# A change to a kernel

A Trainium2 kernel in raw Bass. Each change is traced through the code before it is run; then its result is given, and at the end why.

## The inputs

From the reference program:

~~~python
D_MODEL = 1024
BATCH = 1
SEQ = 512
DEPTH = 2
HEAD_DIM = 64
NSA_HEADS = 8
NSA_KV_HEADS = 2
NSA_GROUP = NSA_HEADS // NSA_KV_HEADS
SB_HEADS = 8
CMP_BLOCK = 32
CMP_STRIDE = 16
SLC_BLOCK = 64
SLC_TOPK = 16
WINDOW = 512
WIN_QBLOCK = 128
SLC_QCHUNK = 64
SB_QBLOCK = 128
D_FF = 2816
CONV_WIDTH = 3
ROPE_THETA = 10000.0
RMS_EPS = 1e-6
NEG_INF = -1e30
FORCE_BONUS = 1e4
NSA_WIDTH = NSA_HEADS * HEAD_DIM
KV_WIDTH = NSA_KV_HEADS * HEAD_DIM
SB_WIDTH = SB_HEADS * HEAD_DIM
IN_SPLITS = (NSA_WIDTH, 6 * KV_WIDTH, 3 * NSA_HEADS, 3 * SB_WIDTH, 2 * D_MODEL)
IN_WIDTH = sum(IN_SPLITS)
DEPTH_2 = 1
NA_HEADS = 8
NA_WIDTH = NA_HEADS * HEAD_DIM
NA_ROWS = 8
NA_COLS = 16
GRID_W = 64
DIL_PAIRS = ((128, 1), (512, 4), (2048, 16))
NB_GROUPS = len(DIL_PAIRS)
NB_HEADS_PER_GROUP = 4
NB_HEADS = NB_GROUPS * NB_HEADS_PER_GROUP
NB_WIDTH = NB_HEADS * HEAD_DIM
ALIBI_MAX_EXP = 8.0
LOCAL_QBLOCK = 64
N_IN = 3 * NA_WIDTH + 3 * NB_WIDTH + 2 * D_MODEL
NORM_EPS = 1e-6
def setup_inputs(seed=0):
    out = dict(first_inputs(seed))
    for name, value in second_inputs(seed + 1).items():
        if name != "x":
            out[name + "_2"] = value
    return out
def setup_inputs(seed=0):
    import zlib
    import numpy as np
    out = dict(_drawn_inputs(seed))
    spreads = {}
    factors = {'ck_pe': 28.492,
     'ck_b1': 48.519,
     'cv_pe': 4.859,
     'cv_b1': 7.888,
     'conv_b': 4.051,
     'g_post_ffn': 3.237,
     'ffn1_pre_g_2': 3.345,
     'ffn1_post_g_2': 4.931,
     'na_rpb_2': 2.773,
     'mix_post_g_2': 2.782,
     'ffn2_pre_g_2': 3.945,
     'ffn2_post_g_2': 5.8}
    for name, (base, spread) in spreads.items():
        noise = np.random.default_rng([zlib.crc32(name.encode()), seed]).standard_normal(out[name].shape)
        drawn = base * np.exp(spread * noise) if base else spread * noise
        out[name] = jnp.asarray(drawn.astype(out[name].dtype))
    for name, factor in factors.items():
        out[name] = (out[name] * factor).astype(out[name].dtype)
    return out
~~~

## The kernel

This version passes the check below. Parts that the changes do not touch are left out, as marked.

~~~python
import concourse.bass as bass
from concourse import mybir
from contextlib import ExitStack
import numpy as np
P = 128
T = 512
D = 1024
KT = D // P
TT = T // P
HD = 64
FF = 2816
FT = FF // P
FH = FT // 2
DEPTH = 2
# ... lines 15 to 19 left out
QSCALE = HD ** -0.5
# ... lines 21 to 23 left out
VL = UL // 2
UNITS = DEPTH * UL + 103
TAB_DMAS = 64
# ... lines 27 to 36 left out
ORDER = (1, 4, 4)
BAND = 48
TOEP = 16 * BAND
WIN = 2 * P
NA_KIND, NA_COL, NA_V = (0, 1, 1, 2), (0, 8, 24, 32), ((0, 1), (4, 5), (5, 6), (2, 3))
V_COL = (0, 16, 32, 48, 8, 24, 40)
# ... lines 43 to 56 left out
        to, (at, n) = (c, CONST_COLS[name]) if name in CONST_COLS else (c2, CONST2_COLS[name])
# ... lines 58 to 86 left out
def build(nc, A, consts, consts2, toep, out):
# ... lines 88 to 92 left out
    with ctx:
        def sem(name):
            return ctx.enter_context(nc.semaphore(name))
        def keep(name, shape, dt=f32):
            return ctx.enter_context(nc.sbuf_tensor(name, shape, dt))
# ... lines 98 to 113 left out
        whi = keep("whi", [P, 2, 2048], f32r)
        wlo = keep("wlo", [P, 2, 2048], f32r)
        sq = keep("sq", [P, 2, T])
        acc = keep("acc", [P, T])
# ... lines 118 to 123 stand in the diff
        ident = C("ident")
        class Region:
            def __enter__(self):
                self.stack = ExitStack()
                self.stack.__enter__()
                return self
            def get(self, name, shape, dt=f32):
                return self.stack.enter_context(nc.sbuf_tensor(name, shape, dt))
            def __exit__(self, *a):
                self.stack.__exit__(*a)
        hh = keep("hh", [P, KT, T], f32r)
        with Region() as r:
            gp_d = r.get("gp_d", [P, D])
        hl = keep("hl", [P, KT, T], f32r)
        with Region() as r:
# ... lines 139 to 201 left out
        with Region() as r:
            with Region() as q:
                a2hi = q.get("a2hi", [P, FT, T], f32r)
                a2lo = q.get("a2lo", [P, FT, T], f32r)
            with Region() as q:
# ... lines 207 to 209 left out
            with Region() as q:
                gp_2 = q.get("gp_2", [P, D])
            with Region() as q:
                cst2 = q.get("cst2", [P, CONST2_N])
                tab = q.get("tab", [P, 8, 8, BAND])
                with Region() as n:
                    bqT = n.get("bqT", [P, 3, 2, T])
                    bkT = n.get("bkT", [P, 3, 2, T])
# ... lines 218 to 227 stand in the diff
                    xg_2 = n.get("xg_2", [P, XG, D])
                oahi = q.get("oahi", [P, 4, T], f32r)
                oalo = q.get("oalo", [P, 4, T], f32r)
                with Region() as n:
                    ob = n.get("ob", [P, 6, T])
                with Region() as n:
                    av = n.get("av", [P, 7, 8 * HD])
# ... lines 235 to 252 stand in the diff
                        astat = m.get("astat", [P, 3, 32])
                with Region() as n:
                    y2hi = n.get("y2hi", [P, KT, T], f32r)
                    y2lo = n.get("y2lo", [P, KT, T], f32r)
                    ga2 = n.get("ga2", [P, T])
                    gb2 = n.get("gb2", [P, T])
        def C2(name):
            at, n = CONST2_COLS[name]
            return cst2[:, at:at + n]
        pair = [ctx.enter_context(nc.psum_tensor(f"pair{i}", [P, 2, 512], f32)) for i in range(4)]
        bank = [pair[i // 2][:, i % 2, :] for i in range(8)]
# ... lines 264 to 268 left out
        tile_done = sem("tile_done")
        dve_read = sem("dve_read")
# ... lines 271 to 284 left out
        S = type("Named", (), SEMS)
# ... lines 286 to 293 left out
        DIL = [(0, t, i, (i,)) for t in range(2) for i in range(TT)] + [(g, t, 2 * u, (2 * u, 2 * u + 1)) for g in (1, 2) for t in range(2) for u in range(2)]
        ND, DIL_END = len(DIL), (4, 8, 10, 12, 14, 16)
        DIL_UNITS = [(DEPTH * VL + u // 2, u % 2) for u in range(34, 43)]
        NA_UNITS = [(DEPTH * VL + u // 2, u % 2) for u in range(43, 49)]
# ... lines 298 to 307 left out
        def _(sp):
# ... lines 309 to 320 left out
            def rows(W, c, ks, s):
                k0, k1 = ks
# ... lines 323 to 357 left out
            for l in range(DEPTH):
                v0 = l * VL
                W = w_in[l]
# ... lines 361 to 404 left out
            W = w_in2[0]
# ... lines 406 to 457 left out
        def _(act):
            def upper(v, s, first=False):
                act.wait_ge(w_loaded[s], 32 * (v + 1))
                if not first:
                    act.wait_ge(tile_done, 4 * v + 2 * s - 2)
                act.activation(whi[:, s, :], raw[:, s, :], ACT.Copy).then_inc(hi_ready, 1)
            def tile(v, s, mt):
                act.wait_ge(tile_done, 4 * v + 2 * s + mt + 1)
# ... lines 466 to 563 left out
            with act.Fori(0, DEPTH) as l:
# ... lines 565 to 567 left out
                def turned(v, s, mt, scale):
# ... lines 569 to 572 left out
                    for qd in range(4):
                        to = 32 * (qd ^ 1)
# ... lines 575 to 671 left out
                for n in range(SBN):
# ... lines 673 to 678 left out
                    act.activation(sW[:, n % 3, :, 0:w], pair[n % 3][:, :, 0:w], ACT.Exp).then_inc(S.w_ready, 1)
# ... lines 680 to 686 left out
                with act.Fori(0, FH) as i:
                    for s in range(2):
                        v = v0 + 16 + i
                        f = 2 * i + s
                        for mt, dst in ((0, tg), (1, tu)):
# ... lines 692 to 696 left out
                            act.activation(dst[:, 0], bank[2 * s + mt][:, :], ACT.Identity,
                                           bias=convc[:, bass.ds(at + 132, 1)], scale=convc[:, bass.ds(at + 88, 1)]).then_inc(S.aff_done, 1)
# ... lines 699 to 701 left out
                        act.activation(a1hi[:, bass.ds(f, 1)].rearrange("p o t -> p (o t)"), tu[:, 1], ACT.Copy).then_inc(S.act_hi_done, 1)
# ... lines 703 to 708 left out
            def ffn2(u0, f0):
                with act.Fori(0, FH) as i:
                    for q in range(2):
# ... lines 712 to 718 left out
                        act.activation(a2hi[:, bass.ds(2 * i + q, 1)].rearrange("p o t -> p (o t)"), tu[:, 1], ACT.Copy).then_inc(S.act_hi_done, 1)
            ffn2(0, DEPTH * FT)
            by_tokens(v2 + 11, 0, len(DOWN_PARTS), 2 * DEPTH)
            def dil_exp(a):
                g, t, i, tiles = DIL[a]
                n = WIN // len(tiles) if g else WIN
                act.wait_ge(S.dil_biased, a + 1)
# ... lines 726 to 731 left out
            for u in range(9):
                g, c = u // 3, u % 3
                dil = ORDER[g]
                v, s = DIL_UNITS[u]
                tile(v, s, 0)
                if c < 2:
                    act.activation((bqT, bkT)[c][:, g, 0].rearrange("p (r l) -> p r l", r=dil),
                                   bank[2 * s][:, :].rearrange("p (l r) -> p r l", r=dil), ACT.Copy,
                                   scale=QSCALE if c == 0 else 1.0).then_inc(S.bqk_act, 1)
                else:
                    to = bv0[:, 0:2] if g == 0 else bv[:, g - 1, 0:2]
                    act.activation(to, bank[2 * s][:, :].rearrange("p (i c) -> p i c", i=2), ACT.Copy).then_inc(S.bqk_act, 1)
# ... lines 744 to 746 left out
                if u == 0:
                    act.wait_ge(S.const2_in, 16)
                    for h in range(4):
                        act.activation(dtab0[:, h], C2("dist0"), ACT.Copy, scale=-SLOPES[h])
                if u == 1:
                    for h in range(8):
                        o = act.activation(dtab[:, h], C2(f"dist{1 + h // 4}"), ACT.Copy, scale=-SLOPES[4 + h])
                    o.then_inc(S.dtab_set, 1)
                if u == 4:
                    act.wait_ge(S.bqk_dve, 3)
                    act.activation(bv0[0:HD, 4:7], bv0[HD:P, 0:3], ACT.Copy).then_inc(S.bqk_act, 1)
            def dil_copy(a):
# ... lines 759 to 761 left out
                act.activation(bPT[:, a % 2], bank[4 + a % 2][:, :].rearrange("p (h c) -> p h c", h=2), ACT.Copy).then_inc(S.dil_copied, 1)
            def back_in_order(u):
                dil = ORDER[u // 2]
# ... lines 765 to 779 stand in the diff
            def na_exp(a):
                act.wait_ge(S.na_biased, a + 1)
                for hf in range(2):
                    o = act.activation(aP[:, a % 3, hf], aP[:, a % 3, hf], ACT.Exp, scale=-1.0,
                                       bias=astat[:, 0, 2 * a + hf:2 * a + hf + 1], accum_out=astat[:, 1, 2 * a + hf:2 * a + hf + 1])
                o.then_inc(S.na_exp, 1)
# ... lines 786 to 825 stand in the diff
                    act.wait_ge(S.na_pv, a - 1)
                act.activation(aPT[:, a % 2], bank[4 + a % 2][:, :].rearrange("p (h c) -> p h c", h=2), ACT.Copy).then_inc(S.na_copied, 1)
            def na_upper(t):
                act.wait_ge(S.na_pv, 4 * t + 4)
                act.activation(oahi[:, t], bank[6 + t % 2][:, :], ACT.Copy).then_inc(S.na_ohi, 1)
            for a in range(16):
                if a + 1 < 16:
                    na_exp(a + 1)
# ... lines 834 to 837 left out
            with act.Fori(0, KT) as m:
# ... lines 839 to 843 left out
        def _(dve):
            def tile(v, s, mt):
                dve.drain()
                dve.wait_ge(tile_done, 4 * v + 2 * s + mt + 1)
            def diagonal(m, i):
# ... lines 849 to 851 left out
                dve.tensor_scalar(diag[:, i % 2], ident, root2[:, i:i + 1], None, ALU.mult).then_inc(S.diag_set, 1)
            def lower(m, i, s0):
                for h in range(2):
                    dve.wait_ge(S.hh_ready, 8 * m + 2 * i + h + 1)
                    dve.tensor_tensor(hl[:, 4 * h:4 * h + 4, i * P:(i + 1) * P], bank[4 * h + held(s0, i)][:, :].rearrange("p (k c) -> p k c", k=4),
                                      hh[:, 4 * h:4 * h + 4, i * P:(i + 1) * P].bitcast(f32), ALU.subtract).then_inc(S.h_ready, 1)
            def by_tokens(s0, n, b, gp, scale=1.0, last=False):
# ... lines 859 to 868 left out
                dve.drain().then_inc(dve_read, n)
# ... lines 870 to 872 left out
                dve.tensor_scalar(halfsum[:, :], sums[:, 0], 1.0 / D, EPS, ALU.mult, ALU.add).then_inc(S.half_set, 1)
# ... lines 874 to 885 left out
            def merged(v, s, yn, hi, lo, gab):
                for b, (vv, ss) in enumerate(((v, s), (v + s, 1 - s))):
                    tile(vv, ss, 1)
                    dve.wait_ge(S.gates_set, 2 * yn + b + 1)
                    dve.tensor_tensor(tmp[:, b], bank[2 * ss + 1][:, :], gab[b][:, :], ALU.mult).then_inc(dve_read, 1)
                dve.drain()
                dve.tensor_tensor(YSUM[:, :], tmp[:, 0], tmp[:, 1], ALU.add).then_inc(S.y_set, 1)
                dve.wait_ge(S.y2_hi, yn + 1)
                dve.tensor_tensor(lo, YSUM[:, :], hi.bitcast(f32), ALU.subtract).then_inc(S.y_ready, 1)
            dve.memset(eps[:, :], EPS)
            dve.memset(acc[:, :], 0.0).then_inc(S.zeros_set, 1)
            dve.memset(warm[:, 1:2], 0.0).then_inc(dve_read, 2)
# ... lines 898 to 948 left out
            with dve.Fori(0, DEPTH) as l:
# ... lines 950 to 1058 left out
                def sb_sums(n):
# ... lines 1060 to 1065 left out
                    dve.scalar_tensor_tensor(L[:, :, 0:w], pair[n % 3][:, :, 0:w], 0.0, sE[n % 2][:, :, 0:w], ALU.max, ALU.add).then_inc(S.L_ready, 1)
# ... lines 1067 to 1072 left out
                def sb_lower(t):
                    dve.wait_ge(S.so_hi, 4 * l + t + 1)
                    dve.tensor_tensor(oslo[:, t], bank[6 + t % 2][:, :], oshi[:, t].bitcast(f32), ALU.subtract).then_inc(S.so_lo, 1)
# ... lines 1076 to 1084 left out
                with dve.Fori(0, FH) as i:
                    for s in range(2):
# ... lines 1087 to 1097 left out
                        dve.drain().then_inc(dve_read, 1)
                        dve.wait_ge(S.gelu_done, FT * l + f + 1)
                        dve.tensor_tensor(tu[:, 1], tg[:, 1], tu[:, 0], ALU.mult).then_inc(S.act_mul, 1)
                        dve.wait_ge(S.act_hi_done, FT * l + f + 1)
                        dve.tensor_tensor(a1lo[:, bass.ds(f, 1)].rearrange("p o t -> p (o t)"), tu[:, 1],
                                          a1hi[:, bass.ds(f, 1)].rearrange("p o t -> p (o t)").bitcast(f32), ALU.subtract).then_inc(S.act_ready, 1)
# ... lines 1104 to 1106 left out
            def ffn2(u0, f0):
                with dve.Fori(0, FH) as i:
                    for q in range(2):
# ... lines 1110 to 1113 left out
                        dve.tensor_tensor(tu[:, 1], bank[2 * s + 1][:, :], tg[:, 0], ALU.mult).then_inc(S.act_mul, 1)
                        dve.drain().then_inc(dve_read, 1)
                        dve.wait_ge(S.act_hi_done, f + 1)
                        dve.tensor_tensor(a2lo[:, bass.ds(2 * i + q, 1)].rearrange("p o t -> p (o t)"), tu[:, 1],
                                          a2hi[:, bass.ds(2 * i + q, 1)].rearrange("p o t -> p (o t)").bitcast(f32), ALU.subtract).then_inc(S.act_ready, 1)
            ffn2(0, DEPTH * FT)
            by_tokens(0, 12, 2 * DEPTH, gp_d, 0.5)
            def dil_bias(a):
                g, t, i, tiles = DIL[a]
                n = WIN // len(tiles) if g else WIN
                dve.wait_ge(S.dil_scores, a + 1)
                if a >= 3:
                    dve.wait_ge(S.dil_transposed, a - 2)
                for hf in range(2):
                    for m, i in enumerate(tiles):
                        h = 2 * t + hf
# ... lines 1130 to 1136 stand in the diff
                g, c = u // 3, u % 3
                dil = ORDER[g]
                v, s = DIL_UNITS[u]
                if u == 8:
# ... lines 1141 to 1143 left out
                if c < 2:
                    dve.tensor_scalar((bqT, bkT)[c][:, g, 1].rearrange("p (r l) -> p r l", r=dil),
                                      bank[2 * s + 1][:, :].rearrange("p (l r) -> p r l", r=dil),
                                      QSCALE if c == 0 else 1.0, None, ALU.mult).then_inc(S.bqk_dve, 1)
                else:
                    to = bv0[:, 2:4] if g == 0 else bv[:, g - 1, 2:4]
                    dve.tensor_copy(to, bank[2 * s + 1][:, :].rearrange("p (i c) -> p i c", i=2)).then_inc(S.bqk_dve, 1)
                dve.drain().then_inc(dve_read, 1)
# ... lines 1152 to 1154 left out
            def dil_scale(a):
                g, t, i, tiles = DIL[a]
                dve.wait_ge(S.dil_exp, a + 1)
                dve.reciprocal(dil_cols(2, g, t, tiles), dil_cols(1, g, t, tiles))
                dve.drain()
# ... lines 1160 to 1170 stand in the diff
                dve.wait_ge(S.alpha_b, t + 1)
                dve.tensor_tensor(bank[4 + t % 2][:, :], ob[:, t], bank[4 + t % 2][:, :], ALU.mult).then_inc(S.alpha_used, 1)
                dve.wait_ge(S.ob_hi, t + 1)
                dve.tensor_tensor(oblo[:, t], bank[4 + t % 2][:, :], obhi[:, t].bitcast(f32), ALU.subtract).then_inc(S.ob_ready, 1)
            def na_bias(a):
                t, i = a // TT, a % TT
                off = NA_COL[i] - 16 * i + 16
                dve.wait_ge(S.na_scores, a + 1)
                if a >= 3:
                    dve.wait_ge(S.na_transposed, a - 2)
                for hf in range(2):
                    o = dve.tensor_tensor_reduce(aP[:, a % 3, hf].rearrange("p (c r) -> p c r", r=8), pair[(a + 1) % 2][:, hf, 0:WIN].rearrange("p (c r) -> p c r", r=8),
                                                 tab[:, 2 * t + hf, :, off:off + 32].rearrange("p r c -> p c r"), -1.0, 3e38, ALU.add, ALU.min, astat[:, 0, 2 * a + hf:2 * a + hf + 1])
                o.then_inc(S.na_biased, 1)
# ... lines 1185 to 1238 stand in the diff
                dve.drain()
                for hf in range(2):
                    o = dve.tensor_scalar(aP[:, a % 3, hf], aP[:, a % 3, hf], astat[:, 2, 2 * a + hf:2 * a + hf + 1], None, ALU.mult)
                o.then_inc(S.na_scaled, 1)
            def na_lower(t):
                dve.wait_ge(S.na_ohi, t + 1)
                dve.tensor_tensor(oalo[:, t], bank[6 + t % 2][:, :], oahi[:, t].bitcast(f32), ALU.subtract).then_inc(S.na_ofree, 1)
            na_bias(1)
            for a in range(16):
                na_scale(a)
                if a + 2 < 16:
                    na_bias(a + 2)
# ... lines 1251 to 1260 left out
        def _(pe):
            wh = [whi[:, s, :] for s in range(2)]
            wl = [wlo[:, s, :] for s in range(2)]
            def opened(v, s):
                pe.wait_ge(lo_ready, 2 * v + s + 3)
                pe.wait_ge(dve_read, 2 * v + s + 1)
            def three(out, wt, inp, start, stop, swap=False):
                for a, b, first, last in ((0, 0, True, False), (0, 1, False, False), (1, 0, False, True)):
                    l, r = (inp[a], wt[b]) if swap else (wt[a], inp[b])
                    o = pe.matmul(out, l, r, start=start and first, stop=stop and last)
                return o
            def cols(s, pattern, k, c0, n, **sizes):
                return [w[s].rearrange("p (k c) -> p k c", k=pattern)[:, k, c0:c0 + n] for w in (wh, wl)]
            def dense(v, s, inp, nk, width, tiles, ready=None):
                opened(v, s)
                if ready is not None:
                    for j, (k, ki) in enumerate(tiles[0][1]):
                        ready(ki)
                        for b, _, c0 in tiles:
                            wt = [w[s][:, k * width + c0:k * width + c0 + P] for w in (wh, wl)]
                            o = three(bank[b][:, :], wt, [inp[0][:, ki], inp[1][:, ki]], j == 0, j == nk - 1)
                            if j == nk - 1:
                                o.then_inc(tile_done, 1)
                    return
                for b, ks, c0 in tiles:
                    for j, (k, ki) in enumerate(ks):
                        wt = [w[s][:, k * width + c0:k * width + c0 + P] for w in (wh, wl)]
                        o = three(bank[b][:, :], wt, [inp[0][:, ki], inp[1][:, ki]], j == 0, j == len(ks) - 1)
                    o.then_inc(tile_done, 1)
            H = (hh, hl)
            def two_tiles(v, s, inp=H, ready=None):
                ks = [(k, k) for k in range(KT)]
                dense(v, s, inp, KT, 256, [(2 * s, ks, 0), (2 * s + 1, ks, P)], ready)
            def gated(v, s, src, nk):
                opened(v, s)
                for b, at, inp, n in ((2 * s, 0, H, KT), (2 * s + 1, KT, src, nk)):
                    for k in range(n):
                        wt = [w[s][:, (at + k) * P:(at + k + 1) * P] for w in (wh, wl)]
                        o = three(bank[b][:, :], wt, [inp[0][:, k], inp[1][:, k]], k == 0, k == n - 1)
                    o.then_inc(tile_done, 1)
            def tokens_major(v, s, n, c0, outs, order=None):
                for i in range(TT):
                    b, at = outs(i)
                    for k in range(KT):
                        inp = [(t[:, k, i * P:(i + 1) * P] if order is None else order(t, k, i)) for t in H]
                        wt = [w[s][:, k * 256 + c0:k * 256 + c0 + n] for w in (wh, wl)]
                        o = three(bank[b][:, at:at + n], wt, inp, k == 0, k == KT - 1, swap=True)
                    yield i, o
            def v_tiles(v, s, order=None, between=None):
                opened(v, s)
                for i, o in tokens_major(v, s, 256, 0, lambda i: (2 * s + i // 2, (i % 2) * 256), order):
                    if i % 2 == 1:
                        o.then_inc(tile_done, 1)
# ... lines 1314 to 1320 left out
            def by_tokens(v, s0, parts, b, inp, ready):
                n = len(parts)
                for j in range(2 * n):
# ... lines 1324 to 1328 left out
                    for i in range(TT):
                        if j == 0 and i == 2:
                            pe.wait_ge(dve_read, 2 * v + s0 + 2)
                        for k in range(k0, k1):
                            wt = [w[s][:, (k - k0) * 512:(k - k0 + 1) * 512] for w in (wh, wl)]
# ... lines 1334 to 1372 left out
            for l in range(DEPTH):
# ... lines 1374 to 1381 left out
                for k in range(KT):
                    wt = [w[1][:, k * 256:k * 256 + 24] for w in (wh, wl)]
# ... lines 1384 to 1392 left out
                for p in range(CMPL):
                    for g in range(2):
                        rows = slice(g * HD, (g + 1) * HD)
# ... lines 1396 to 1417 left out
                for h in range(8):
                    rows = slice((h % 2) * HD, (h % 2 + 1) * HD)
# ... lines 1420 to 1424 left out
                def sb_v(t, j):
# ... lines 1426 to 1430 left out
                    for k in range(2 * (j % 4), 2 * (j % 4) + 2):
                        wt = [w[s][:, k * 256:k * 256 + 256] for w in (wh, wl)]
# ... lines 1433 to 1435 left out
                def nsa_score(a):
# ... lines 1437 to 1440 left out
                    for hf in range(2):
                        rows = slice(hf * HD, (hf + 1) * HD)
# ... lines 1443 to 1498 left out
                def z_scores(n):
# ... lines 1500 to 1502 left out
                    for hf in range(2):
                        rows = slice(hf * HD, (hf + 1) * HD)
# ... lines 1505 to 1560 left out
            def ffn2_up(u0, m):
                with pe.Fori(0, FH) as i:
                    for q in range(2):
                        two_tiles(v2 + i + (u0 + q) // 2, (u0 + q) % 2, H, h_tiles(m) if q == 0 else None)
# ... lines 1565 to 1567 left out
            def place(dil):
                def at(t, k, i):
                    if dil == 1:
                        return t[:, k, i * P:(i + 1) * P]
                    by = t[:, k].rearrange("p (l r) -> p r l", r=dil)
                    return by[:, i * dil // TT:(i + 1) * dil // TT, :]
# ... lines 1574 to 1586 stand in the diff
                pe.wait_ge(S.bqk_dve, 9)
                dil_score(0)
            for u, (v, s) in enumerate(DIL_UNITS):
                g, c = u // 3, u % 3
                if c < 2:
                    two_tiles(v, s, H, h_tiles(5) if u == 0 else None)
                else:
                    v_tiles(v, s, place(ORDER[g]), first_score if u == 8 else None)
            def dil_transpose(a):
                if a >= 2:
                    pe.wait_ge(S.dil_copied, a - 1)
                pe.wait_ge(S.dil_scaled, a + 1)
                for hf in range(2):
                    for b in range(2):
                        at = hf * WIN + b * P
                        o = pe.transpose(bank[4 + a % 2][:, at:at + P], bP[:, a % 3, hf, b * P:(b + 1) * P], ident)
                o.then_inc(S.dil_transposed, 1)
            def dil_values(a):
                g, t, i0, tiles = DIL[a]
                u = 2 * g + t
                if i0 == 0:
                    if u >= 2:
                        pe.wait_ge(S.ob_copied, u - 1)
                    add_zeros(6 + u % 2, True)
                pe.wait_ge(S.dil_copied, a + 1)
                for b in range(2):
                    i = i0 if g == 0 else tiles[b]
                    for hf in range(2):
                        cols_ = slice((2 * t + hf) * HD, (2 * t + hf + 1) * HD)
                        vt = bv0[:, BAND_V[i][b], cols_] if g == 0 else bv[:, g - 1, i, cols_]
# ... lines 1617 to 1631 stand in the diff
            def alpha_spread(t):
                if t >= 2:
                    pe.wait_ge(S.ob_ready, t - 1)
                pe.matmul(bank[4 + t % 2][:, :], C2("sel")[0:4, (t % 2) * P:(t % 2 + 1) * P], alp[:, t // 2], start=True, stop=True).then_inc(S.alpha_b, 1)
            def na_score(a):
                t, i = a // TT, a % TT
                if a >= 2:
# ... lines 1639 to 1645 stand in the diff
                o.then_inc(S.na_scores, 1)
            def turned_values(j):
# ... lines 1648 to 1697 stand in the diff
                if a >= 2:
                    pe.wait_ge(S.na_copied, a - 1)
                elif a == 0:
                    pe.wait_ge(S.ob_ready, 6)
                pe.wait_ge(S.na_scaled, a + 1)
                for hf in range(2):
                    for b in range(2):
                        at = hf * WIN + b * P
                        o = pe.transpose(bank[4 + a % 2][:, at:at + P], aP[:, a % 3, hf, b * P:(b + 1) * P], ident)
# ... lines 1707 to 1756 left out
~~~

## The check

Each version is built for the chip and then run in the instruction-level simulator with its race detector on. The run must end, and the outputs must be finite and agree with the reference within bounds. A version can fail by a data race, a semaphore race, a deadlock, NaN or inf, wrong values, a read of memory that it has not written, or a refusal by the build. The simulator fills memory that was never written with NaN and refuses most reads of bytes that still belong to an earlier tile.

## Change 1, to the kernel above

~~~diff
--- before.py
+++ after.py
@@ -118,6 +118,7 @@
         tmp = keep("tmp", [P, 2, T])
         rs, tg, tu = sq, sq, tmp
         sE = (sq, tmp)
+        aqT = [sq[:, 0], sq[:, 1], tmp[:, 0], tmp[:, 1]]
         def C(name):
             at, n = CONST_COLS[name]
             return cst[:, at:at + n]
@@ -218,10 +219,12 @@
                     with Region() as m:
                         bv0 = m.get("bv0", [P, 7, 4 * HD])
                         bv = m.get("bv", [P, 2, TT, 4 * HD])
+                with Region() as n:
+                    lseT = n.get("lseT", [4, 3, T])
                 obhi = q.get("obhi", [P, 6, T], f32r)
                 oblo = q.get("oblo", [P, 6, T], f32r)
                 with Region() as n:
-                    aqT = n.get("aqT", [P, 4, T])
+                    n.get("gap_ak", [P, 4, T])
                     akT = n.get("akT", [P, 4, T])
                 with Region() as n:
                     gq_2 = n.get("gq_2", [P, D])
@@ -235,18 +238,20 @@
                     with Region() as m:
                         bstat = m.get("bstat", [P, 3, 48])
                         lse = m.get("lse", [P, 48])
-                        m.get("gap_dil", [P, 320])
+                        m.get("gap_dil", [P, 64])
                         with Region() as k:
                             dtab0 = k.get("dtab0", [P, 4, 3 * P])
                             dtab = k.get("dtab", [P, 8, P])
                             bP = k.get("bP", [P, 3, 2, WIN])
                             bPT = k.get("bPT", [P, 2, 2, WIN])
+                            avT01 = k.get("avT01", [P, 2, T])
                         with Region() as k:
-                            lseT = k.get("lseT", [4, 3, T])
+                            k.get("gap_alp", [4, 1792])
                             alp = k.get("alp", [4, 3, T])
                             mz = k.get("mz", [4, 2, T])
                     with Region() as m:
-                        avT = m.get("avT", [P, 4, T])
+                        m.get("gap_av", [P, 2, T])
+                        avT23 = m.get("avT23", [P, 2, T])
                         aP = m.get("aP", [P, 3, 2, WIN])
                         aPT = m.get("aPT", [P, 2, 2, WIN])
                         namask_bf = m.get("namask_bf", [P, 3, 32], bf16)
@@ -765,15 +770,32 @@
                 act.wait_ge(S.dil_pv, DIL_END[u])
                 act.activation(ob[:, u].rearrange("p (l r) -> p r l", r=dil),
                                bank[6 + u % 2][:, :].rearrange("p (r l) -> p r l", r=dil), ACT.Copy).then_inc(S.ob_copied, 1)
+            def na_project(u):
+                v, s = NA_UNITS[u]
+                tile(v, s, 0)
+                if u < 2:
+                    act.activation(aqT[2 * u].rearrange("p (i r c) -> p r i c", i=TT, r=8),
+                                   bank[0][:, :].rearrange("p (r i c) -> p r i c", i=TT, r=8), ACT.Copy, scale=QSCALE).then_inc(S.aqk_act, 1)
+                else:
+                    to = ((avT01, avT23)[u % 2][:, 0] if u < 4 else akT[:, 2 * (u % 2)])
+                    act.activation(to.rearrange("p (c r) -> p r c", r=8), bank[0][:, :].rearrange("p (r c) -> p r c", r=8), ACT.Copy).then_inc(S.aqk_act, 1)
+            def na_refill(u):
+                v, s = NA_UNITS[u]
+                upper(v + 1, s)
             for a in range(ND):
                 if a + 1 < ND:
                     dil_exp(a + 1)
                 dil_copy(a)
                 if a - 1 in DIL_END:
                     back_in_order(DIL_END.index(a - 1))
+                if a % 6 == 0 and a < 15:
+                    na_project(a // 6)
+                if a == 4 or a == 10:
+                    na_refill(a // 6)
             act.drain()
             act.activation(lse[:, :], bstat[:, 1, :], ACT.Ln).then_inc(S.ln_done, 1)
             back_in_order(5)
+            na_refill(2)
             def alpha_upper(t):
                 act.wait_ge(S.alpha_used, t + 1)
                 act.activation(obhi[:, t], bank[4 + t % 2][:, :], ACT.Copy).then_inc(S.ob_hi, 1)
@@ -786,40 +808,31 @@
             def turned_values(j):
                 act.wait_ge(S.av_turned, j + 1)
                 act.activation(av[:, j], bank[6][:, :], ACT.Copy).then_inc(S.av_act, 1)
-            for u, (v, s) in enumerate(NA_UNITS):
-                tile(v, s, 0)
-                if u < 2:
-                    act.activation(aqT[:, 2 * u].rearrange("p (i r c) -> p r i c", i=TT, r=8),
-                                   bank[2 * s][:, :].rearrange("p (r i c) -> p r i c", i=TT, r=8), ACT.Copy, scale=QSCALE).then_inc(S.aqk_act, 1)
-                else:
-                    to = (avT, akT)[u // 2 - 1][:, 2 * (u % 2)]
-                    act.activation(to.rearrange("p (c r) -> p r c", r=8), bank[2 * s][:, :].rearrange("p (r c) -> p r c", r=8), ACT.Copy).then_inc(S.aqk_act, 1)
-                if u == 4:
-                    alpha_upper(4)
-                    alpha_upper(5)
-                    turned_values(0)
-                if u == 5:
-                    turned_values(4)
-                    na_exp(0)
-                if u == 3:
-                    alpha_upper(0)
-                    alpha_upper(1)
-                upper(v + 1, s)
-                if u == 0:
-                    act.wait_ge(S.lseT_done, 1)
-                    for g in range(3):
-                        dil = ORDER[g]
-                        o = act.activation(lseT[:, g].rearrange("p (l r) -> p r l", r=dil),
-                                           bank[4 + g][0:4, :].rearrange("p (r l) -> p r l", r=dil), ACT.Copy)
-                    o.then_inc(S.lseT_ready, 1)
-                if u == 1:
-                    act.wait_ge(S.mx_ready, 1)
-                    act.activation(alp[:, :, :], alp[:, :, :], ACT.Exp).then_inc(S.aexp_done, 1)
-                if u == 3:
-                    alpha_upper(2)
-                    alpha_upper(3)
-                if u >= 4:
-                    turned_values(4 * u - 14)
+            na_project(3)
+            act.wait_ge(S.lseT_done, 1)
+            for g in range(3):
+                dil = ORDER[g]
+                o = act.activation(lseT[:, g].rearrange("p (l r) -> p r l", r=dil),
+                                   bank[4 + g][0:4, :].rearrange("p (r l) -> p r l", r=dil), ACT.Copy)
+            o.then_inc(S.lseT_ready, 1)
+            na_refill(3)
+            na_project(4)
+            act.wait_ge(S.mx_ready, 1)
+            act.activation(alp[:, :, :], alp[:, :, :], ACT.Exp).then_inc(S.aexp_done, 1)
+            alpha_upper(0)
+            alpha_upper(1)
+            turned_values(0)
+            na_refill(4)
+            alpha_upper(2)
+            alpha_upper(3)
+            turned_values(2)
+            na_project(5)
+            alpha_upper(4)
+            alpha_upper(5)
+            turned_values(4)
+            na_exp(0)
+            na_refill(5)
+            turned_values(6)
             def na_copy(a):
                 act.wait_ge(S.na_transposed, a + 1)
                 if a >= 2:
@@ -1130,7 +1143,7 @@
                         col = 16 * g + 4 * h + i
                         at = BAND_KEY[i] - P * i + P
                         far = dtab0[:, h, at:at + WIN] if g == 0 else dtab[:, 4 * (g - 1) + h]
-                        o = dve.tensor_tensor_reduce(bP[:, a % 3, hf, m * P:m * P + n], pair[(a + 1) % 2][:, hf, m * P:m * P + n], far,
+                        o = dve.tensor_tensor_reduce(bP[:, a % 3, hf, m * P:m * P + n], pair[1][:, hf, m * P:m * P + n], far,
                                                      -1.0, 3e38, ALU.add, ALU.min, bstat[:, 0, col:col + 1])
                 o.then_inc(S.dil_biased, 1)
             for u in range(9):
@@ -1160,11 +1173,24 @@
                 pr = bP[:, a % 3].rearrange("p h (i k) -> p h i k", i=len(tiles))
                 by = dil_cols(2, g, t, tiles).rearrange("p h (i o) -> p h i o", o=1).broadcast_to([P, 2, len(tiles), WIN // len(tiles)])
                 dve.tensor_tensor(pr, pr, by, ALU.mult).then_inc(S.dil_scaled, 1)
+            def na_project(u):
+                v, s = NA_UNITS[u]
+                tile(v, s, 1)
+                if u < 2:
+                    dve.tensor_scalar(aqT[2 * u + 1].rearrange("p (i r c) -> p r i c", i=TT, r=8),
+                                      bank[1][:, :].rearrange("p (r i c) -> p r i c", i=TT, r=8), QSCALE, None, ALU.mult).then_inc(S.aqk_dve, 1)
+                else:
+                    to = ((avT01, avT23)[u % 2][:, 1] if u < 4 else akT[:, 2 * (u % 2) + 1])
+                    dve.tensor_copy(to.rearrange("p (c r) -> p r c", r=8), bank[1][:, :].rearrange("p (r c) -> p r c", r=8)).then_inc(S.aqk_dve, 1)
+                dve.drain().then_inc(dve_read, 1)
             dil_bias(1)
             for a in range(ND):
                 dil_scale(a)
                 if a + 2 < ND:
                     dil_bias(a + 2)
+                if a == 4 or a == 10:
+                    na_project(a // 6)
+            na_project(2)
             dve.wait_ge(S.ln_done, 1)
             dve.tensor_tensor(lse[:, :], lse[:, :], bstat[:, 0, :], ALU.subtract).then_inc(S.lse_ready, 1)
             def alpha_lower(t):
@@ -1185,54 +1211,41 @@
             def turned_values(j):
                 dve.wait_ge(S.av_turned, j + 1)
                 dve.tensor_copy(av[:, j], bank[7][:, :]).then_inc(S.av_dve, 1)
-            for u, (v, s) in enumerate(NA_UNITS):
-                if u == 3:
-                    alpha_lower(0)
-                    alpha_lower(1)
-                if u == 4:
-                    alpha_lower(4)
-                    alpha_lower(5)
-                    turned_values(1)
-                if u == 5:
-                    turned_values(5)
-                    dve.wait_ge(S.tab_in, 16 * TAB_DMAS)
-                    na_bias(0)
-                tile(v, s, 1)
-                if u < 2:
-                    dve.tensor_scalar(aqT[:, 2 * u + 1].rearrange("p (i r c) -> p r i c", i=TT, r=8),
-                                      bank[2 * s + 1][:, :].rearrange("p (r i c) -> p r i c", i=TT, r=8), QSCALE, None, ALU.mult).then_inc(S.aqk_dve, 1)
-                else:
-                    to = (avT, akT)[u // 2 - 1][:, 2 * (u % 2) + 1]
-                    dve.tensor_copy(to.rearrange("p (c r) -> p r c", r=8), bank[2 * s + 1][:, :].rearrange("p (r c) -> p r c", r=8)).then_inc(S.aqk_dve, 1)
-                dve.drain().then_inc(dve_read, 1)
-                if u == 0:
-                    dve.wait_ge(S.lseT_ready, 1)
-                    dve.tensor_tensor(mz[:, 0], lseT[:, 0], lseT[:, 1], ALU.max)
-                    dve.drain()
-                    dve.tensor_tensor(mz[:, 0], mz[:, 0], lseT[:, 2], ALU.max)
-                    dve.drain()
-                    for g in range(3):
-                        o = dve.tensor_tensor(alp[:, g], lseT[:, g], mz[:, 0], ALU.subtract)
-                    o.then_inc(S.mx_ready, 1)
-                if u == 1:
-                    dve.wait_ge(S.aexp_done, 1)
-                    dve.tensor_tensor(mz[:, 1], alp[:, 0], alp[:, 1], ALU.add)
-                    dve.drain()
-                    dve.tensor_tensor(mz[:, 1], mz[:, 1], alp[:, 2], ALU.add)
-                    dve.drain()
-                    dve.reciprocal(mz[:, 0], mz[:, 1])
-                    dve.drain()
-                    for g in range(3):
-                        o = dve.tensor_tensor(alp[:, g], alp[:, g], mz[:, 0], ALU.mult)
-                    o.then_inc(S.alpha_ready, 1)
-                    dve.wait_ge(S.ob_copied, 6)
-                if u == 3:
-                    alpha_lower(2)
-                    alpha_lower(3)
-                if u == 4:
-                    dve.wait_ge(S.const2_in, 16)
-                    dve.tensor_copy(namask_bf[:, :, :], C2("namask").rearrange("p (a c) -> p a c", a=3)).then_inc(S.namask_set, 1)
-                    turned_values(3)
+            dve.wait_ge(S.lseT_ready, 1)
+            dve.tensor_tensor(mz[:, 0], lseT[:, 0], lseT[:, 1], ALU.max)
+            dve.drain()
+            dve.tensor_tensor(mz[:, 0], mz[:, 0], lseT[:, 2], ALU.max)
+            dve.drain()
+            for g in range(3):
+                o = dve.tensor_tensor(alp[:, g], lseT[:, g], mz[:, 0], ALU.subtract)
+            o.then_inc(S.mx_ready, 1)
+            na_project(3)
+            dve.wait_ge(S.aexp_done, 1)
+            dve.tensor_tensor(mz[:, 1], alp[:, 0], alp[:, 1], ALU.add)
+            dve.drain()
+            dve.tensor_tensor(mz[:, 1], mz[:, 1], alp[:, 2], ALU.add)
+            dve.drain()
+            dve.reciprocal(mz[:, 0], mz[:, 1])
+            dve.drain()
+            for g in range(3):
+                o = dve.tensor_tensor(alp[:, g], alp[:, g], mz[:, 0], ALU.mult)
+            o.then_inc(S.alpha_ready, 1)
+            dve.wait_ge(S.ob_copied, 6)
+            alpha_lower(0)
+            alpha_lower(1)
+            turned_values(1)
+            na_project(4)
+            alpha_lower(2)
+            alpha_lower(3)
+            turned_values(3)
+            dve.wait_ge(S.const2_in, 16)
+            dve.tensor_copy(namask_bf[:, :, :], C2("namask").rearrange("p (a c) -> p a c", a=3)).then_inc(S.namask_set, 1)
+            alpha_lower(4)
+            alpha_lower(5)
+            turned_values(5)
+            dve.wait_ge(S.tab_in, 16 * TAB_DMAS)
+            na_bias(0)
+            na_project(5)
             def na_scale(a):
                 dve.wait_ge(S.na_exp, a + 1)
                 dve.reciprocal(astat[:, 2, 2 * a:2 * a + 2], astat[:, 1, 2 * a:2 * a + 2])
@@ -1574,13 +1587,13 @@
                 return at
             def dil_score(a):
                 g, t, i, tiles = DIL[a]
-                if a >= 2:
-                    pe.wait_ge(S.dil_biased, a - 1)
+                if a >= 1:
+                    pe.wait_ge(S.dil_biased, a)
                 for m, i in enumerate(tiles):
                     k0, n = (BAND_KEY[i], WIN) if g == 0 else (P * i, P)
                     for hf in range(2):
                         rows = slice(hf * HD, (hf + 1) * HD)
-                        o = pe.matmul(pair[(a + 1) % 2][:, hf, m * P:m * P + n], bqT[rows, g, t, i * P:(i + 1) * P], bkT[rows, g, t, k0:k0 + n], start=True, stop=True)
+                        o = pe.matmul(pair[1][:, hf, m * P:m * P + n], bqT[rows, g, t, i * P:(i + 1) * P], bkT[rows, g, t, k0:k0 + n], start=True, stop=True)
                 o.then_inc(S.dil_scores, 1)
             def first_score():
                 pe.wait_ge(S.bqk_act, 9)
@@ -1617,15 +1630,36 @@
                         o = pe.matmul(bank[6 + u % 2][hf * HD:(hf + 1) * HD, i * P:(i + 1) * P], vt, bPT[:, a % 2, hf, b * P:(b + 1) * P],
                                       start=False, stop=i == TT - 1 and b == 1)
                 o.then_inc(S.dil_pv, 1)
+            def na_quarter(p):
+                u, b, q = p // 8, p // 4 % 2, p % 4
+                v, s = NA_UNITS[u]
+                if q == 0:
+                    opened(v, s)
+                    if u > 0:
+                        pe.wait_ge((S.aqk_act, S.aqk_dve)[b], u)
+                for k in (2 * q, 2 * q + 1):
+                    wt = [w[s][:, k * 256 + b * P:k * 256 + (b + 1) * P] for w in (wh, wl)]
+                    o = three(bank[b][:, :], wt, [hh[:, k], hl[:, k]], k == 0, k == KT - 1)
+                if q == 3:
+                    o.then_inc(tile_done, 1)
             pe.wait_ge(S.bqk_act, 10)
             pe.wait_ge(S.bqk_dve, 10)
             dil_score(1)
+            for q in range(4):
+                na_quarter(q)
+            quarter = 4
             for a in range(-1, ND):
                 if 2 <= a + 3 < ND:
                     dil_score(a + 3)
+                if 0 <= a < ND - 1:
+                    na_quarter(quarter)
+                    quarter += 1
                 if a + 1 < ND:
                     dil_transpose(a + 1)
                 if a >= 0:
+                    if a % 3 == 0 and quarter < 24:
+                        na_quarter(quarter)
+                        quarter += 1
                     dil_values(a)
             def grid(ap):
                 return ap.rearrange("p (r c) -> p r c", r=8)
@@ -1639,7 +1673,7 @@
                     pe.wait_ge(S.na_biased, a - 1)
                 for hf in range(2):
                     rows = slice(hf * HD, (hf + 1) * HD)
-                    pe.matmul(pair[(a + 1) % 2][:, hf, 0:WIN], aqT[rows, t, i * P:(i + 1) * P], akT[rows, t, 8 * NA_COL[i]:8 * NA_COL[i] + WIN], start=True, stop=False)
+                    pe.matmul(pair[(a + 1) % 2][:, hf, 0:WIN], aqT[t][rows, i * P:(i + 1) * P], akT[rows, t, 8 * NA_COL[i]:8 * NA_COL[i] + WIN], start=True, stop=False)
                 for hf in range(2):
                     mask = namask_bf[:, NA_KIND[i]].rearrange("p (c o) -> p c o", o=1).broadcast_to([P, 32, 8])
                     o = pe.matmul(pair[(a + 1) % 2][:, hf, 0:WIN].rearrange("p (c r) -> p c r", r=8), ident_bf[:, :], mask, start=False, stop=True)
@@ -1648,50 +1682,49 @@
                 if j >= 2:
                     pe.wait_ge((S.av_act, S.av_dve)[j % 2], j // 2)
                 for f in range(4):
-                    o = pe.transpose(bank[6 + j % 2][:, f * P:(f + 1) * P], avT[:, f, 8 * V_COL[j]:8 * V_COL[j] + P], ident)
+                    o = pe.transpose(bank[6 + j % 2][:, f * P:(f + 1) * P], (avT01, avT23)[f // 2][:, f % 2, 8 * V_COL[j]:8 * V_COL[j] + P], ident)
                 o.then_inc(S.av_turned, 1)
             pe.wait_ge(S.dil_biased, ND)
-            ks = [(k, k) for k in range(KT)]
-            for u, (v, s) in enumerate(NA_UNITS):
-                dense(v, s, H, KT, 256, [(2 * s, ks, 0)])
-                if u == 3:
-                    pe.wait_ge(S.const2_in, 16)
-                    pe.wait_ge(S.alpha_ready, 1)
-                    alpha_spread(0)
-                    alpha_spread(1)
-                if u == 4:
-                    alpha_spread(4)
-                    alpha_spread(5)
-                    pe.wait_ge(S.aqk_act, 4)
-                    pe.wait_ge(S.aqk_dve, 4)
-                    pe.wait_ge(S.ob_copied, 6)
-                    turned_values(0)
-                    turned_values(1)
-                if u == 5:
-                    turned_values(4)
-                    turned_values(5)
-                    pe.wait_ge(S.aqk_act, 5)
-                    pe.wait_ge(S.aqk_dve, 5)
-                    pe.wait_ge(S.namask_set, 1)
-                    na_score(0)
-                dense(v, s, H, KT, 256, [(2 * s + 1, ks, P)])
-                if u == 0:
-                    pe.wait_ge(S.lse_ready, 1)
-                    pe.wait_ge(S.dil_copied, ND)
-                    pe.wait_ge(S.ob_copied, 5)
-                    for g in range(3):
-                        for i in range(TT):
-                            o = pe.transpose(bank[4 + g][0:4, i * P:(i + 1) * P],
-                                             lse[:, 16 * g:16 * g + 16].rearrange("p (h i) -> p i h", i=TT)[:, i], ident)
-                    o.then_inc(S.lseT_done, 1)
-                if u == 3:
-                    alpha_spread(2)
-                    alpha_spread(3)
-                if u == 4:
-                    turned_values(2)
-                    turned_values(3)
-                if u == 5:
-                    turned_values(6)
+            for q in range(24, 28):
+                na_quarter(q)
+            pe.wait_ge(S.lse_ready, 1)
+            pe.wait_ge(S.dil_copied, ND)
+            pe.wait_ge(S.ob_copied, 5)
+            for g in range(3):
+                for i in range(TT):
+                    o = pe.transpose(bank[4 + g][0:4, i * P:(i + 1) * P],
+                                     lse[:, 16 * g:16 * g + 16].rearrange("p (h i) -> p i h", i=TT)[:, i], ident)
+            o.then_inc(S.lseT_done, 1)
+            for q in range(28, 38):
+                na_quarter(q)
+            pe.wait_ge(S.const2_in, 16)
+            pe.wait_ge(S.alpha_ready, 1)
+            alpha_spread(0)
+            alpha_spread(1)
+            pe.wait_ge(S.aqk_act, 4)
+            pe.wait_ge(S.aqk_dve, 4)
+            pe.wait_ge(S.ob_copied, 6)
+            turned_values(0)
+            turned_values(1)
+            for q in range(38, 40):
+                na_quarter(q)
+            alpha_spread(2)
+            alpha_spread(3)
+            turned_values(2)
+            turned_values(3)
+            for q in range(40, 44):
+                na_quarter(q)
+            alpha_spread(4)
+            alpha_spread(5)
+            turned_values(4)
+            turned_values(5)
+            pe.wait_ge(S.aqk_act, 5)
+            pe.wait_ge(S.aqk_dve, 5)
+            pe.wait_ge(S.namask_set, 1)
+            na_score(0)
+            for q in range(44, 48):
+                na_quarter(q)
+            turned_values(6)
             pe.wait_ge(S.aqk_act, 6)
             pe.wait_ge(S.aqk_dve, 6)
             def na_transpose(a):
~~~

### Trace

1. The diff in order.
 - `aqT` becomes four views of `sq` and `tmp`; `gap_ak` takes its old bytes.
 - `lseT` moves to its own region before `obhi`; `gap_dil` goes 320→64; `avT01` joins the `bPT` region; `gap_alp` and `gap_av` pad; `avT23` is new.
 - ACT: `na_project`/`na_refill` at a = 0, 6, 12 and a = 4, 10, then a straight-line tail.
 - DVE: `dil_bias` reads `pair[1]` only; `na_project` at a = 4, 10 and after the loop; straight-line tail.
 - PE: `dil_score` writes `pair[1]` only and waits `dil_biased >= a`; `na_quarter` uses banks 0 and 1; `na_score` and `turned_values` use the new names; straight-line tail.

2. SBUF layout, relative to the start of `bqT`. `bqT` 0-12K, `bkT` 12-24K, `bv0` 24-31K, `bv` 31-39K. Each region pops, so `obhi` is 0-12K, `oblo` 12-24K, `gap_ak` 24-32K, `akT` 32-40K. Then `oahi` is 24-32K, `oalo` 32-40K, `ob` 40-52K, and `av` 40-54K.

3. Above `av`, in bytes from 54K:
 - `bstat`+`lse` 0-768, gap to 1024, `dtab0` to 7168, `dtab` to 11264, `bP` to 17408, `bPT` to 21504, `avT01` to 25600.
 - The other view has `alp` 8192-14336 and `mz` 14336-18432.
 - The NA view has `avT23` 4096-8192, `aP` 8192-14336, `aPT` to 18432, `namask_bf` to 18624, `astat` to 19008.
 - This stack now ends 25600 + 14336 = 39936 bytes above `av`'s start, against 36864 before, also the end of `gb2`. Growth is 3072 bytes. Constants and other regions are left out, so the total cannot be formed.

4. Does an early projection write on live bytes? `avT01` is written at ACT a = 12 and by DVE after its loop; it overlaps neither `bPT`, `bP` nor `astat`. `avT23` covers `dtab0` and part of `dtab`, but its producer quarters 24-31 follow `pe.wait_ge(S.dil_biased, ND)`. Closed. `akT` covers `bv`; quarters 32 and up are issued after all `dil_values`, and the Trainium skill's TensorE page says matmuls start and complete in program order, so `tile_done` covers those reads.

5. `lseT` lies on `bqT` and `obhi`. ACT writes it after `lseT_done`, which follows `dil_score(15)` on PE. DVE reads it before `mx_ready`, and ACT waits `mx_ready` before `alpha_upper(0)` writes `obhi`. Closed. `alp` and `mz` cover `dtab`, `bP`, `bPT`; their first write is after `lseT_ready`, hence after `dil_values(15)`. `aP` covers `alp`; `na_bias(0)` waits `na_scores` 1, issued after `alpha_spread(5)`.

6. `av[:, j]` lies exactly on `ob[:, j]`. ACT writes j = 0, 2, 4 after `alpha_upper` 1, 3, 5 (`alpha_used` 2, 4, 6). DVE writes j = 1, 3, 5 after its own `alpha_lower(j)`, which waits for `ob_hi`, raised only after the read. j = 6 lies past `ob`. Closed.

7. `aqT` in `sq`/`tmp`: the printed earlier uses are the feed-forward and SB stages. The second-block norm lines are left out. The DIL and NA code printed does not touch either buffer. `merged` writes `tmp` later, after DVE's `na_bias(15)` waited for 16 `na_scores`. No printed line conflicts.

8. Quarters by hand. 0-3 come before the loop. Then a=0: 4,5; a=1: 6; a=2: 7; a=3: 8,9; a=4: 10; a=5: 11; a=6: 12,13; a=7: 14; a=8: 15; a=9: 16,17; a=10: 18; a=11: 19; a=12: 20,21; a=13: 22; a=14: 23. At a=15 `quarter < 24` is false. The tail's 24-27, 28-37, 38-39, 40-43, 44-47 complete the 48.

9. Banks 0 and 1: unit 43 has s = 1, yet uses banks 0 and 1, last used by unit 42. `pe.wait_ge(S.bqk_act, 10)` and `bqk_dve` 10 stood before `dil_score(1)` overwrote the same `pair[0]`. ACT's ten is nine units plus the u == 4 copy. DVE's tenth increment is left out. With one `bqk_dve` increment per unit and `first_score` asking 9 before unit 8 is finished, ten means unit 8 too. `opened` alone only covers units two back; `(S.aqk_act, S.aqk_dve)[b] >= u` at q == 0 covers the previous unit for each bank. Closed.

10. `pair[1]`: `dil_score(a)` waits `dil_biased >= a`, so `dil_bias(a-1)` has read it. Does single buffering deadlock? PE iteration a issues `dil_score(a+3)`, needing `dil_bias(a+2)`. That is DVE iteration a, needing `dil_exp(a)` (ACT iteration a-1), `dil_scores` a+3 (PE iteration a-1) and `dil_transposed` a (PE iteration a-2). ACT iteration a-2 needs `dil_transpose(a-2)`, PE iteration a-3. All earlier. For a = 1 it needs `dil_bias(0)`, whose call is left out but must precede `dil_bias(1)`.

11. Projection waits in the loop.
 - Quarter 8 (PE 3) needs `aqk_act` 1 from ACT a=0, which needs quarter 3.
 - Quarter 12 (PE 6) needs `aqk_dve` 1 from DVE a=4, which needs quarter 7 (PE 2).
 - Quarter 16 (PE 9) needs ACT a=6, which needs quarter 11 (PE 5), and the refill at ACT a=4, needing quarter 7.
 - Quarter 20 (PE 12) needs DVE a=10, needing quarter 15 (PE 8).
 - ACT a=12 needs quarter 19 (PE 11), issued before `dil_transpose(12)`, which `dil_copy(12)` already needs.
 - The refill at a=10 needs quarter 15. No cycle.

12. Refill formula: `upper(v + 1, s)` waits `tile_done >= 4(v+1)+2s-2`, i.e. both tiles of unit (v, s). So `whi` is overwritten only after its quarters end. Order of units stays 0..5, matching the weight stream.

13. Tail. Quarters 24-27, then `lse_ready` (DVE after `na_project(2)`, fed by quarter 23, and `ln_done`). ACT `na_project(3)` needs quarter 27, then `lseT_done`. Quarter 28 needs `aqk_dve` 3; quarter 32 needs `aqk_act` 4 and `na_refill(2)`; quarter 36 needs `aqk_dve` 4, from DVE after `lseT_ready`. ACT `na_refill(3)` needs quarter 31, `na_project(4)` quarter 35, then the Exp; DVE raises `alpha_ready`. PE is past quarter 37 and waits only for that. Closed.

14. Later tail. `alpha_spread(2)` waits `ob_ready` 1, `turned_values(2)` waits `av_act` 1, raised before `na_refill(4)`, itself needing quarter 39, issued before `alpha_spread(2)`. Quarter 40 needs `aqk_act` 5 and `na_refill(3)`. ACT `na_project(5)` needs quarter 43, issued before `alpha_spread(4)`. `na_score(0)` needs counts 5 and `namask_set`; DVE sets it before `alpha_lower(4)`. `na_bias(0)` then `na_project(5)`; quarters 44-47 wait only `aqk_dve` 5. `turned_values(6)` needs `av_act` 3, raised before `na_exp(0)`. All meet.

15. PSUM in the tail: bank 6 holds the third `lseT` part; PE's `alpha_ready` wait orders its read before `turned_values(0)`. Bank 7 is freed by `ob_copied` 6. `na_score(0)` takes banks 2 and 3 while 0 and 1 accumulate; `na_score(1)` follows counts 6. The PSUM page's clearing rule is per bank, so interleaved quarters keep their sums.

16. Operands: float32 views of equal shape, `aqT[t][rows, ...]` indexes a two-dimensional view, and `(avT01, avT23)[f // 2][:, f % 2]` gives f = 0..3 as unit 2's and unit 3's halves, matching the old `avT`.

17. Forecast: no fault was found. The riskiest new access is quarter 0 and onward in bank pair 0 while the dilated scores run; `bqk_act` 10, `bqk_dve` 10 and the `aqk` waits close it. What remains open is 3072 bytes of SBUF growth and unseen uses of `sq` and `tmp`. A pass is expected.

Verdict before the run: it passes the check (chance of passing: 80 in 100).

### Result

The version passed the check.

## Why change 1 passed

A near version failed with a data race:

~~~text
RaceCondition: Single-core race (core 0)
READ(bv0) without proper synchronization with prior op WRITE(aqT) which is Activation instruction #1125, but this READ is only synchronized with Activation instructions through #1124.
Prior Instruction I-2715 : ACT Activation wait:S[tile_done]>=351 out=[dt.float32@aqT_set:[[2048, 128], [16, 8], [128, 4], [1, 16]]] in=[dt.float32@pair0_set:[[1024, 128], [1, 512]], 0, 0.125, 0] func=ActivationFunctionType.Copy  update:S[aqk_act]++1
[cut]
~~~

From that version to this one (the hunks that bear on the fault; 4 others are left out):

~~~diff
--- before.py
+++ after.py
@@ -119,4 +119,5 @@
         rs, tg, tu = sq, sq, tmp
         sE = (sq, tmp)
+        aqT = [sq[:, 0], sq[:, 1], tmp[:, 0], tmp[:, 1]]
         def C(name):
             at, n = CONST_COLS[name]
@@ -219,8 +220,10 @@
                         bv0 = m.get("bv0", [P, 7, 4 * HD])
                         bv = m.get("bv", [P, 2, TT, 4 * HD])
+                with Region() as n:
+                    lseT = n.get("lseT", [4, 3, T])
                 obhi = q.get("obhi", [P, 6, T], f32r)
                 oblo = q.get("oblo", [P, 6, T], f32r)
                 with Region() as n:
-                    aqT = n.get("aqT", [P, 4, T])
+                    n.get("gap_ak", [P, 4, T])
                     akT = n.get("akT", [P, 4, T])
                 with Region() as n:
@@ -770,8 +775,8 @@
                 tile(v, s, 0)
                 if u < 2:
-                    act.activation(aqT[:, 2 * u].rearrange("p (i r c) -> p r i c", i=TT, r=8),
+                    act.activation(aqT[2 * u].rearrange("p (i r c) -> p r i c", i=TT, r=8),
                                    bank[0][:, :].rearrange("p (r i c) -> p r i c", i=TT, r=8), ACT.Copy, scale=QSCALE).then_inc(S.aqk_act, 1)
                 else:
-                    to = (avT, akT)[u // 2 - 1][:, 2 * (u % 2)]
+                    to = ((avT01, avT23)[u % 2][:, 0] if u < 4 else akT[:, 2 * (u % 2)])
                     act.activation(to.rearrange("p (c r) -> p r c", r=8), bank[0][:, :].rearrange("p (r c) -> p r c", r=8), ACT.Copy).then_inc(S.aqk_act, 1)
             def na_refill(u):
@@ -1173,8 +1178,8 @@
                 tile(v, s, 1)
                 if u < 2:
-                    dve.tensor_scalar(aqT[:, 2 * u + 1].rearrange("p (i r c) -> p r i c", i=TT, r=8),
+                    dve.tensor_scalar(aqT[2 * u + 1].rearrange("p (i r c) -> p r i c", i=TT, r=8),
                                       bank[1][:, :].rearrange("p (r i c) -> p r i c", i=TT, r=8), QSCALE, None, ALU.mult).then_inc(S.aqk_dve, 1)
                 else:
-                    to = (avT, akT)[u // 2 - 1][:, 2 * (u % 2) + 1]
+                    to = ((avT01, avT23)[u % 2][:, 1] if u < 4 else akT[:, 2 * (u % 2) + 1])
                     dve.tensor_copy(to.rearrange("p (c r) -> p r c", r=8), bank[1][:, :].rearrange("p (r c) -> p r c", r=8)).then_inc(S.aqk_dve, 1)
                 dve.drain().then_inc(dve_read, 1)
~~~

The easiest break is the query projection moved into the dilated loop. ACT calls `na_project(0)` at a = 0, right after `dil_copy(0)`. PE's `dil_values` then still reads `bv0` and `bv`, up to a = 15.

Counted from the start of `bqT`, `bv0` holds 24–31 KiB and `bv` 31–39 KiB. In the near version `aqT` was `[P, 4, T]` after `oblo`, at 24–32 KiB, so `aqT[:, 0]` lay on the first two blocks of `bv0`. The message names that write: its wait of 351 fits `tile(v, s, 0)` of unit 0, with input from `pair0_set` and scale 0.125. The read is synchronized only through ACT #1124, while the write is #1125. The reader's instruction is cut; it is likely the matmul in `dil_values(0)`, which waits for `dil_copied` 1, raised just before the projection.

`aqT = [sq[:, 0], sq[:, 1], tmp[:, 0], tmp[:, 1]]` removes the overlap, and `gap_ak` keeps `akT` at 32–40 KiB. `akT` is written only from quarters 32 and up, issued after every `dil_values`. The TensorE page says matmuls complete in program order, so `tile_done` orders those writes. Apart from `aqT` itself, the printed dilated and NA code touches neither `sq` nor `tmp`. The rule comes from the message: a write over bytes that another engine still reads needs a wait covering the read.

On a chip. No chip run of this version is shown, and a pass in the simulator leaves that open.

The trace in hindsight. The forecast was right. Step 7 decided it, with the byte map of step 2, though no step tested an early `aqT` write against `bv0`; step 17 named PSUM banks as the riskiest access.

Step 4 is false in "`avT23` covers `dtab0`": it covers only the last 3072 bytes, 4096 to 7168. Its "`akT` covers `bv`" is false too: `akT` at 32–40 KiB misses the first KiB of `bv`, 31–32 KiB. Step 5 is false in "`alp` and `mz` cover `dtab`, `bP`, `bPT`": they cover the last 3072 bytes of `dtab`, all of `bP` and the first 1024 of `bPT`. Step 15 is false in "while 0 and 1 accumulate": `na_score(0)` stands between quarters 43 and 44, when bank 0's sum is complete and bank 1's has not begun. None of the conclusions changes.

The quarter table, the 39936 and 36864 byte ends and the semaphore counts recount correctly. Step 7 on earlier uses of `sq` and `tmp`, step 9 on the tenth `bqk_dve` and step 10 on `dil_bias(0)` rested on left-out lines; the pass settles these and the 3072 bytes of growth for this check.

To carry over. When a projection is moved up into a loop that still reads older tiles, compare the byte range of its destination with every tile that loop reads, and find the wait that orders the last such read before the first write.
